# A change to a kernel

A Trainium2 kernel in Tile. Each change is traced through the code before it is run; then its result is given, and at the end why.

## The inputs

From the reference program:

~~~python
D_MODEL = 1024
BATCH = 1
SEQ = 512
DEPTH = 2
N_A = DEPTH // 2
N_B = DEPTH - N_A
DIFF_HEADS = 8
DIFF_HEAD_DIM = 64
DIFF_V_DIM = 2 * DIFF_HEAD_DIM
DIFF_QK_WIDTH = DIFF_HEADS * 2 * DIFF_HEAD_DIM
DIFF_V_WIDTH = DIFF_HEADS * DIFF_V_DIM
MLA_HEADS = 8
MLA_NOPE = 128
MLA_ROPE = 64
MLA_V = 128
Q_LORA = 384
KV_LORA = 256
D_FF = 4 * D_MODEL
ROPE_THETA = 10000.0
EPS = 1e-6
SUBLN_EPS = 1e-5
Q_BLOCK = 128
kernel_name = "yoco_diffattn_mla_hybrid"
_drawn_inputs = setup_inputs
def setup_inputs(seed: int = 0) -> dict:
    key = jax.random.key(seed)
    ks = jax.random.split(key, 24)
    return {
        "x": jax.random.normal(ks[0], (BATCH, SEQ, D_MODEL), jnp.float32),
        "attn_norm_g": _g(ks[1], (DEPTH, D_MODEL)),
        "w_qkv_a": _w(ks[2], (N_A, D_MODEL, 2 * DIFF_QK_WIDTH + DIFF_V_WIDTH), D_MODEL),
        "lambda_q1": 0.1 * jax.random.normal(ks[3], (N_A, DIFF_HEAD_DIM), jnp.float32),
        "lambda_k1": 0.1 * jax.random.normal(ks[4], (N_A, DIFF_HEAD_DIM), jnp.float32),
        "lambda_q2": 0.1 * jax.random.normal(ks[5], (N_A, DIFF_HEAD_DIM), jnp.float32),
        "lambda_k2": 0.1 * jax.random.normal(ks[6], (N_A, DIFF_HEAD_DIM), jnp.float32),
        "subln_g": _g(ks[7], (N_A, DIFF_V_DIM)),
        "w_o_a": _w(ks[8], (N_A, DIFF_V_WIDTH, D_MODEL), DIFF_V_WIDTH),
        "kv_in_norm_g": _g(ks[9], (D_MODEL,)),
        "w_dkv": _w(ks[10], (D_MODEL, KV_LORA + MLA_ROPE), D_MODEL),
        "kv_norm_g": _g(ks[11], (KV_LORA,)),
        "w_ukv": _w(ks[12], (KV_LORA, MLA_HEADS * (MLA_NOPE + MLA_V)), KV_LORA),
        "w_dq": _w(ks[13], (N_B, D_MODEL, Q_LORA), D_MODEL),
        "q_norm_g": _g(ks[14], (N_B, Q_LORA)),
        "w_uq": _w(ks[15], (N_B, Q_LORA, MLA_HEADS * (MLA_NOPE + MLA_ROPE)), Q_LORA),
        "w_o_b": _w(ks[16], (N_B, MLA_HEADS * MLA_V, D_MODEL), MLA_HEADS * MLA_V),
        "mlp_norm_g": _g(ks[17], (DEPTH, D_MODEL)),
        "w_up": _w(ks[18], (DEPTH, D_MODEL, D_FF), D_MODEL),
        "w_down": _w(ks[19], (DEPTH, D_FF, D_MODEL), D_FF),
        "final_norm_g": _g(ks[20], (D_MODEL,)),
    }
def setup_inputs(seed=0):
    import zlib
    import numpy as np
    out = dict(_drawn_inputs(seed))
    spreads = {}
    factors = {'lambda_q1': 2.863,
     'lambda_q2': 8.0,
     'subln_g': 3.788,
     'kv_in_norm_g': 8.0,
     'kv_norm_g': 8.0,
     'q_norm_g': 8.0,
     'mlp_norm_g': 2.678,
     'final_norm_g': 2.941}
    for name, (base, spread) in spreads.items():
        noise = np.random.default_rng([zlib.crc32(name.encode()), seed]).standard_normal(out[name].shape)
        drawn = base * np.exp(spread * noise) if base else spread * noise
        out[name] = __import__('jax').numpy.asarray(drawn.astype(out[name].dtype))
    for name, factor in factors.items():
        out[name] = (out[name] * factor).astype(out[name].dtype)
    return out
~~~

## The kernel

This version passes the check below.

~~~python
import math
from contextlib import ExitStack
import numpy as np
import concourse.bass as bass
import concourse.tile as tile
from concourse import mybir
from concourse._compat import with_exitstack
F32 = mybir.dt.float32
F32R = mybir.dt.float32r
AF = mybir.ActivationFunctionType
ALU = mybir.AluOpType
P = 128
T = 512
NT = T // P
D = 1024
KD = D // P
DFF = 4096
NH = 8
HD = 64
EPS = 1e-6
SUBLN_EPS = 1e-5
LAMBDA_INIT = 0.8 - 0.6 * math.exp(-0.3 * 0)
SCALE_A = HD ** -0.5
SCALE_B = (128 + 64) ** -0.5
MASKED = -1e30
KEY_RESTS = 4
G_ATTN_A, G_ATTN_B, G_MLP_A, G_MLP_B, G_KVIN, G_KV, G_Q, G_SUB = 0, 8, 16, 24, 32, 40, 42, 45
G_ROWS = 46
class Engines:
    class Ordered:
        def __init__(self, owner, engine):
            self.owner, self.engine = owner, engine
        def __getattr__(self, name):
            op = getattr(self.engine, name)
            if not (self.owner.loads_kept if name == "dma_start" else self.owner.kept):
                return op
            def call(*args, **kw):
                return self.owner.tc.keep_in_program_order(op(*args, **kw))
            return call
    def __init__(self, tc):
        self.tc, self.kept, self.loads_kept = tc, False, False
        self.vector, self.scalar, self.tensor, self.gpsimd, self.sync = (
            self.Ordered(self, e) for e in (tc.nc.vector, tc.nc.scalar, tc.nc.tensor, tc.nc.gpsimd, tc.nc.sync))
class Weights:
    RAW, DEPTH = 4, 3
    def __init__(self, nc, pool, size):
        self.nc, self.pool, self.size = nc, pool, size
        self.specs, self.raws, self.parts = [], [], []
        self.taken = self.split = 0
        self.eng = nc.vector
    def add(self, name, shape, loads, beside=False, outs=None, eng=None):
        self.specs.append((name, shape, loads, beside, outs, eng or self.eng))
        return len(self.specs) - 1
    def tile(self, dt, name, tag, shape, bufs):
        n = shape[1] * shape[2]
        assert n <= self.size, (name, shape)
        t = self.pool.tile([P, self.size], dt, name=name, tag=tag, bufs=bufs)
        return t[:, :n].rearrange("p (a b) -> p a b", b=shape[2])
    def load(self, upto, queue=None):
        while len(self.raws) < min(upto, len(self.specs)):
            name, shape, loads, *_ = self.specs[len(self.raws)]
            raw = self.tile(F32, name + "r", "raw", shape, self.RAW)
            for to, src in loads:
                (queue or self.nc.sync).dma_start(raw[to], src)
            self.raws.append(raw)
    def prep_h(self, upto):
        while len(self.parts) < min(upto, len(self.specs)):
            n = len(self.parts)
            self.load(n + 1)
            name, shape, _, beside, outs, eng = self.specs[n]
            h = self.tile(F32R, name + "h", "wh", (P, shape[1], shape[2] * (2 if beside else 1)), self.DEPTH)
            l = h if beside else self.tile(F32R, name + "l", "wl", shape, self.DEPTH)
            for d, v in outs or [(lambda t: t[:, :, :shape[2]], lambda t: t)]:
                self.nc.scalar.copy(d(h), v(self.raws[n]))
            self.parts.append((h, l))
    def prep(self, upto):
        self.prep_h(upto)
        while self.split < min(upto, len(self.specs)):
            n = self.split
            name, shape, _, beside, outs, eng = self.specs[n]
            h, l = self.parts[n]
            to = l[:, :, shape[2]:] if beside else l
            for d, v in outs or [(lambda t: t[:, :, :shape[2]], lambda t: t)]:
                eng.tensor_sub(d(to), v(self.raws[n]), d(h).bitcast(F32))
            self.raws[n] = None
            self.split += 1
            self.load(n + 1 + self.RAW)
    def get(self, n):
        assert n == self.taken, (n, self.taken, self.specs[n][0])
        self.taken += 1
        self.prep(n + 1)
        got, self.parts[n] = self.parts[n], None
        return got
    def ahead(self):
        self.prep(self.taken + 1)
class Filler:
    def __init__(self, jobs):
        self.gen = self.chain(jobs)
        self.left = sum(c for c, _ in jobs)
        self.debt = 0.0
    @staticmethod
    def chain(jobs):
        for _, job in jobs:
            yield from job()
    def pull(self, us):
        self.debt += us
        while self.debt > 0:
            c = next(self.gen, None)
            if c is None:
                self.left = self.debt = 0.0
                return
            self.debt -= c
            self.left -= c
    def drain(self):
        self.pull(1e9)
class Later:
    def __init__(self):
        self.now, self.count, self.due = 0.0, 0, []
    def add(self, us, fn):
        self.count += 1
        self.due.append((self.now + us, self.count, fn))
        self.due.sort(key=lambda d: d[:2])
    def spent(self, us):
        self.now += us
        while self.due and self.due[0][0] <= self.now:
            self.due.pop(0)[2]()
    def flush(self):
        while self.due:
            self.due.pop(0)[2]()
class Weave:
    def __init__(self, later):
        self.active, self.later, self.fill = [], later, None
    def tick(self, share, fill):
        n = max(1, len(self.active))
        for t in list(self.active):
            if next(t, StopIteration) is StopIteration:
                self.active.remove(t)
            else:
                fill.pull(share / n)
        if not self.active:
            fill.pull(share)
    def run(self, tasks, per, fill, marks):
        total, n = fill.left, 0
        self.fill = fill
        while n < len(tasks) * per or self.active:
            if n % per == 0 and n < len(tasks) * per:
                self.active.insert(0, tasks[n // per])
            (n0, us0), (n1, us1) = next(((p, q) for p, q in zip(marks, marks[1:]) if n < q[0]), (marks[-1],) * 2)
            target = us1 if n1 == n0 else us0 + (us1 - us0) * (n + 1 - n0) / (n1 - n0)
            self.tick(max(0.0, target - (total - fill.left)), fill)
            n += 1
        fill.drain()
    def need(self, there):
        while not there():
            if self.fill.left > 0:
                self.fill.pull(3 * PASS * 512)
            else:
                self.later.flush()
def side(jobs, task, every):
    fill = Filler(jobs)
    while next(task, StopIteration) is not StopIteration:
        fill.pull(every)
    fill.drain()
ALL = slice(None)
UNIT = 1152
PASS = 0.000422
POOL, DVE = (lambda nc: nc.gpsimd), (lambda nc: nc.vector)
SPACE = 0.5
OUT_US = (2.3, 2.6)
ROPE_US = (7, 9.0)
AT_TABLES = 3.5
AT_B = (6.5, 10.0)
AT_U = (19.0, 22.0)
AT_C = (29.0, 30.5)
ROPE_E = (DVE, DVE)
W_E = DVE
FIRST_E = ()
FIRST_BE = ()
LAT_E = (DVE, DVE)
KV_TAGS = ("tr", "s")
V0_TAGS = ("o", "s")
QR_TAG = "tr"
OP_TAGS = ("acc", "s", "acc", "s", "acc")
FIRST_A, FIRST_B = 8.0, 6.0
LAG_A = (2, 1, 2, 2)
LAG_B = (1, 1, 2, 2)
LAG_N = (2, 2, 4, 1)
MARKS_A = ((0, 8.0), (56, 104.0), (76, 128.0))
MARKS_B = ((0, 3.0), (24, 22.5), (36, 36.2), (48, 38.0), (70, 54.0))
ORDER_A = (1, 2, 4, 3, 9, 5, 10, 6, 11, 7)
@with_exitstack
def trunk(ctx: ExitStack, tc: tile.TileContext, io: dict, out: bass.AP):
    nc = Engines(tc)
    PSUM = bass.MemoryType.PSUM
    const = ctx.enter_context(tc.tile_pool(name="const", bufs=1))
    wp = ctx.enter_context(tc.tile_pool(name="wp", bufs=1))
    ap = ctx.enter_context(tc.tile_pool(name="ap", bufs=1))
    ps = ctx.enter_context(tc.tile_pool(name="ps", bufs=1, space=PSUM))
    NBIG = 43
    BANKS = {"acc": 3, "s": 2, "tr": 2, "o": 1}
    def big(name, dt=F32):
        return ap.tile([P, T], dt, name=name, tag="big", bufs=NBIG)
    def small(name, n=8):
        return ap.tile([P, n], F32, name=name, tag="small", bufs=48)
    def bank(name, tag):
        return ps.tile([P, T], F32, name=name, tag=tag, bufs=BANKS[tag])
    def xs_set(name):
        t = [[ap.tile([P, 4, T], F32R, name=f"{name}{n}{m}", tag="xs", bufs=4) for m in "hl"] for n in range(2)]
        return t, [tuple(t[c // 4][m][:, c % 4, :] for m in range(2)) for c in range(KD)]
    W = Weights(nc, wp, UNIT)
    later = Later()
    weave = Weave(later)
    def w_view(w, c0, n, k0, nk):
        return w.rearrange("(k p) m -> p k m", p=P)[:, k0:k0 + nk, c0:c0 + n]
    def w_unit(w, c0, n, k0, nk, name, **kw):
        return W.add(name, (P, nk, n), [((ALL,), w_view(w, c0, n, k0, nk))], **kw)
    turned = [(lambda t: t.rearrange("p k (m j z) -> p (k m) j z", z=2, j=HD // 2),
               lambda t: t.rearrange("p k (m z j) -> p (k m) j z", z=2, j=HD // 2))]
    def w_units(w, c0, n, name, k0=0, nk=KD, step=4, **kw):
        return [(w_unit(w, c0, n, k, min(step, k0 + nk - k), f"{name}_{k}", **kw), k - k0, min(step, k0 + nk - k))
                for k in range(k0, k0 + nk, step)]
    def rsqrt_cols(dst, ms, eps, scale=None):
        n = ms.shape[1]
        e = small("rs_e", n)
        if scale is None:
            nc.vector.tensor_scalar_add(e, ms, eps)
        else:
            nc.vector.tensor_scalar(e, ms, scale, eps, op0=ALU.mult, op1=ALU.add)
        nc.gpsimd.tensor_tensor(dst, e, mhalf.to_broadcast([P, n]), op=ALU.pow)
    def transposes(dst, src_of, n=NT):
        for i in range(n):
            nc.tensor.transpose(dst[:, i * P:(i + 1) * P], src_of(i), ident)
    def row_ps(cols, name):
        dst = bank(name + "_ps", "tr")
        transposes(dst, lambda i: cols[:, i:i + 1].to_broadcast([P, P]))
        return dst
    def split_into(h, l, src, scale=None):
        if scale is None:
            nc.scalar.copy(h, src)
            nc.vector.tensor_sub(l, src, h.bitcast(F32))
        else:
            nc.scalar.activation(h, src, AF.Copy, scale=scale)
            nc.vector.scalar_tensor_tensor(l, src, scale, h.bitcast(F32), op0=ALU.mult, op1=ALU.subtract)
    def split(src, name, scale=None, tiles=None):
        h, l = tiles or (big(name + "h", F32R), big(name + "l", F32R))
        split_into(h, l, src, scale)
        return h, l
    def mm3(dst, a, b, start, stop):
        (ah, al), (bh, bl) = a, b
        nc.tensor.matmul(dst, ah, bh, start=start, stop=False)
        nc.tensor.matmul(dst, ah, bl, start=False, stop=False)
        nc.tensor.matmul(dst, al, bh, start=False, stop=stop)
        us = 3 * PASS * max(256, dst.shape[-1])
        later.spent(us)
        return us
    def sub(pair, *idx):
        return tuple(t[idx] for t in pair)
    def square_sum(src, accum, first, eng=POOL):
        if first:
            nc.scalar.activation(accum, src, AF.Square)
        else:
            sq = big("sq")
            nc.scalar.activation(sq, src, AF.Square)
            eng(nc).tensor_add(accum, accum, sq)
    def col_sums(src, dst, name):
        d = bank(name + "ps", "tr")
        for i in range(NT):
            nc.tensor.matmul(d[:, 2 * i:2 * i + 2], src[:, i * P:(i + 1) * P], ones[:, 0:2].bitcast(F32),
                             start=True, stop=True)
        nc.vector.tensor_copy(dst, d[:, 0:2 * NT:2])
    def project(units, xs, name, done, n_m=2):
        nk = sum(n for _, _, n in units)
        def job():
            dsts = [bank(f"{name}_{m}", "acc") for m in range(n_m)]
            for u, k0, n in units:
                w = W.get(u)
                for m in range(n_m):
                    for k in range(n):
                        yield mm3(dsts[m], sub(w, ALL, k, slice(m * P, (m + 1) * P)), xs[k0 + k],
                                  k0 + k == 0, k0 + k == nk - 1)
                        if m == k == 0:
                            W.ahead()
                    if k0 + n == nk:
                        done(m, dsts[m])
        return nk * n_m * 3 * PASS * T, job
    def values(units, wsel, xs, nk, rcol, got, name, tags=("acc", "acc")):
        def job(ws=None):
            if ws is None:
                ws = [(W.get(u), k0, n) for u, k0, n in units]
            for pr in range(2):
                vh, vl = big(f"{name}vh{pr}", F32R), big(f"{name}vl{pr}", F32R)
                dst = bank(f"{name}vps{pr}", tags[pr])
                for ii in range(2):
                    tok = slice((2 * pr + ii) * P, (2 * pr + ii + 1) * P)
                    for w, k0, n in ws:
                        for k in range(n):
                            yield mm3(dst[:, ii * 256:(ii + 1) * 256], sub(xs[k0 + k], ALL, tok),
                                      wsel(w, k), k0 + k == 0, k0 + k == nk - 1)
                for ii in range(2):
                    def part(ii=ii, dst=dst, vh=vh, vl=vl, pr=pr):
                        cols = slice(ii * 256, (ii + 1) * 256)
                        split_into(vh[:, cols], vl[:, cols], dst[:, cols],
                                   None if rcol is None else rcol[:, 2 * pr + ii:2 * pr + ii + 1])
                    later.add(ii * SPACE, part)
                later.add(SPACE, lambda vh=vh, vl=vl: got.append((vh, vl)))
                W.ahead()
        return nk * NT * 3 * PASS * 256, job
    def v_of(got):
        return lambda hh: lambda j: sub(got[j // 2], ALL, slice((j % 2) * 256 + hh * P, (j % 2) * 256 + (hh + 1) * P))
    def out_proj(w, heads, h0, n, finish, name, tags=("acc",)):
        step = 2
        units = [w_unit(w, m * P, step * P, h0, n, f"{name}w{h0}{m}") for m in range(0, KD, step)]
        def job():
            for at, u in enumerate(units):
                wu = W.get(u)
                for m in range(step):
                    c = step * at + m
                    dst = bank(f"{name}{h0}{c}", tags[c % len(tags)])
                    for k in range(n):
                        yield mm3(dst, sub(wu, ALL, k, slice(m * P, (m + 1) * P)), heads[h0 + k], k == 0, k == n - 1)
                        if m == k == 0:
                            W.ahead()
                    nc.vector.tensor_add(res[:, c, :], dst, res[:, c, :])
                    if finish is not None:
                        finish(c)
        return n * KD * 3 * PASS * T, job
    HALVES = (slice(0, HD), slice(HD, P))
    key_heads, keys_read = [], set()
    key_rests = [[const.tile([P, T], F32R, name=f"krest{n}{c}") for c in range(2)] for n in range(KEY_RESTS)]
    for pair in key_rests:
        for c in range(2):
            nc.gpsimd.memset(pair[c][HALVES[1 - c], :].bitcast(F32), 0.0)
    def stack_q(t, name):
        got = [big(f"{name}s{c}", F32R) for c in range(2)]
        def step(c):
            own, other, s = HALVES[c], HALVES[1 - c], got[c]
            nc.scalar.copy(s[own, :], t[own, :])
            nc.vector.tensor_sub(s[other, :], t[own, :], s[own, :].bitcast(F32))
        return got, [lambda: step(0), lambda: step(1)]
    def stack_k(t, name):
        at, old = len(key_heads), key_heads[-len(key_rests):]
        assert at < len(key_rests) or old[0] in keys_read, "the slot's last keys are still to be read"
        got = [[big(f"{name}d{c}", F32R) for c in range(2)], key_rests[at % len(key_rests)]]
        key_heads.append(int(name[1:]))
        def step(c):
            own, other = HALVES[c], HALVES[1 - c]
            s, rest = got[0][c], got[1][c]
            nc.scalar.copy(s[own, :], t[own, :])
            nc.scalar.copy(s[other, :], t[own, :])
            nc.vector.tensor_sub(rest[own, :], t[own, :], s[own, :].bitcast(F32))
        return got, [lambda: step(0), lambda: step(1)]
    def plain(t, name):
        h, l = big(name + "h", F32R), big(name + "l", F32R)
        return (h, l), [lambda: split_into(h, l, t)]
    def mm2(dst, q, k, rest, tok, n, start):
        nc.tensor.matmul(dst, q[:, tok], k[:, :n], start=start, stop=False)
        nc.tensor.matmul(dst, q[:, tok], rest[:, :n], start=False, stop=True)
        later.spent(2 * PASS * max(256, n))
    def rope(src, tabs, got, name, parts=plain):
        cosr, sinr = tabs
        t, sw = big(name + "t"), big(name + "sw")
        def turn():
            ROPE_E[0](nc).tensor_mul(sw, sw, sinr)
        later.add(0, lambda: nc.vector.stream_shuffle(sw, src, [r ^ 1 for r in range(32)]))
        later.add(SPACE, lambda: nc.vector.tensor_mul(t, src, cosr))
        later.add(2 * SPACE, turn)
        later.add(ROPE_US[0], lambda: ROPE_E[1](nc).tensor_add(t, t, sw))
        def done():
            pair, steps = parts(t, name)
            for n, step in enumerate(steps + [lambda: got.append(pair)]):
                later.add(min(n, len(steps) - 1) * SPACE, step)
        later.add(ROPE_US[1], done)
    def tables(rb, name):
        cosr, sinr = big(name + "c"), big(name + "s")
        nc.vector.tensor_mul(cosr, cos0, rb)
        nc.vector.tensor_mul(sinr, sin0, rb)
        return cosr, sinr
    def wait(ticks):
        for _ in range(ticks):
            yield
    def softmax_parts(s, i, scale, total, name):
        n = P * (i + 1)
        st = small(name + "st", 1)
        sm = big(name + "sm")
        nc.vector.tensor_tensor_reduce(
            sm[:, :n], s[:, :n], mask[:, T - n:], -scale, 3e38, ALU.add, ALU.min, st)
        nc.scalar.activation(sm[:, :n], sm[:, :n], AF.Exp, bias=st, scale=-1.0, accum_out=total)
        return sm
    class Head:
        def __init__(self, name, at, quarter, hh):
            self.name, self.at, self.quarter, self.hh = name, at, quarter, hh
            self.o = self.a = None
    def attend(hd, a, i, lag):
        name, gq, ii = hd.name, i // 2, i % 2
        if ii == 0:
            hd.a = [ap.tile([P, 4, 2 * P], F32R, name=f"{name}at{n}{gq}", tag=f"at{n}", bufs=2) for n in "hl"]
        ath, atl = hd.a
        tr = bank(f"{name}tr{i}", "tr")
        transposes(tr, lambda j: a[:, j * P:(j + 1) * P], i + 1)
        cols = (ALL, slice(0, i + 1), slice(ii * P, (ii + 1) * P))
        src = tr[:, :(i + 1) * P].rearrange("p (j q) -> p j q", q=P)
        nc.scalar.copy(ath[cols], src)
        nc.vector.tensor_sub(atl[cols], src, ath[cols].bitcast(F32))
        if ii == 0:
            return
        yield from wait(lag)
        if gq == 0:
            hd.o = bank(name + "o", "o")
        weave.need(lambda: len(hd.quarter.v) == 2)
        vs = hd.quarter.vs(hd.hh)
        for j in range(i + 1):
            lo = P if j == i else 0
            mm3(hd.o[:, gq * 2 * P + lo:(gq + 1) * 2 * P], vs(j), (ath[:, j, lo:], atl[:, j, lo:]), j == 0, j == i)
    def task_a(hd, i, heads):
        name, n, tok = hd.name, P * (i + 1), slice(i * P, (i + 1) * P)
        qt = hd.quarter
        weave.need(lambda: len(qt.qs) > hd.hh and len(qt.ks) > hd.hh)
        q, k = qt.qs[hd.hh], qt.ks[hd.hh]
        if i == 0:
            hd.z = small(name + "z", 4)
        z0, z1 = hd.z[:, i:i + 1], small(name + "z1", 1)
        got = []
        for c in range(2):
            s = bank(f"{name}s{i}{c}", "s")
            mm2(s[:, :n], q[c], k[0][c], k[1][c], tok, n, True)
            got.append(softmax_parts(s, i, SCALE_A, (z0, z1)[c], f"{name}{i}{c}"))
        if i == NT - 1:
            keys_read.add(hd.at)
        yield from wait(LAG_A[1])
        p0, p1 = got
        f = small(name + "f", 1)
        nc.vector.reciprocal(f, z1)
        nc.vector.tensor_scalar(f, f, z0, nlam, op0=ALU.mult, op1=ALU.mult)
        nc.vector.scalar_tensor_tensor(p0[:, :n], p1[:, :n], f, p0[:, :n], op0=ALU.mult, op1=ALU.add)
        yield from wait(LAG_A[2])
        yield from attend(hd, p0, i, LAG_A[3])
        if i < NT - 1:
            return
        yield from wait(LAG_N[0])
        osb = big(name + "osb")
        nc.scalar.copy(osb, hd.o)
        yield from wait(LAG_N[1])
        otok = bank(name + "otok", "tr")
        transposes(otok, lambda j: osb[:, j * P:(j + 1) * P])
        ss, r = small(name + "ss", 4), small(name + "r", 4)
        junk = big(name + "junk")
        for j in range(NT):
            cols = slice(j * P, (j + 1) * P)
            nc.scalar.activation(junk[:, cols], otok[:, cols], AF.Square, accum_out=ss[:, j:j + 1])
        e = small(name + "e", 4)
        nc.vector.scalar_tensor_tensor(e, hd.z, SUBLN_EPS, hd.z, op0=ALU.mult, op1=ALU.mult)
        nc.vector.scalar_tensor_tensor(e, ss, 1.0 / P, e, op0=ALU.mult, op1=ALU.add)
        nc.gpsimd.tensor_tensor(r, e, mhalf.to_broadcast([P, 4]), op=ALU.pow)
        yield from wait(LAG_N[2] + LAG_N[3])
        rbo = row_ps(r, name + "rb")
        nc.vector.scalar_tensor_tensor(osb, osb, gsub, rbo, op0=ALU.mult, op1=ALU.mult)
        heads[hd.at] = split(osb, name + "on")
    def task_b(hd, i, heads):
        name, n, tok = hd.name, P * (i + 1), slice(i * P, (i + 1) * P)
        qt = hd.quarter
        weave.need(lambda: len(qt.qs) > hd.hh and len(qt.ks) > hd.hh and qt.qr and krs)
        s = bank(f"{name}s{i}", "s")
        mm3(s[:, :n], sub(qt.qs[hd.hh], ALL, tok), sub(qt.ks[hd.hh], ALL, slice(0, n)), True, False)
        mm2(s[:, :n], qt.qr[0][hd.hh], *krs[0], tok, n, False)
        tot, rcp = small(name + "tot", 1), small(name + "rc", 1)
        p = softmax_parts(s, i, SCALE_B, tot, f"{name}{i}")
        yield from wait(LAG_B[1])
        nc.vector.reciprocal(rcp, tot)
        nc.vector.tensor_scalar_mul(p[:, :n], p[:, :n], rcp)
        yield from wait(LAG_B[2])
        yield from attend(hd, p, i, LAG_B[3])
        if i == NT - 1:
            yield from wait(LAG_N[0])
            heads[hd.at] = split(hd.o, name + "on")
    w_qkv = io["w_qkv_a"].rearrange("o d m -> (o d) m")
    w_oa = io["w_o_a"].rearrange("o d m -> (o d) m")
    w_dkv, w_ukv = io["w_dkv"], io["w_ukv"]
    w_dq = io["w_dq"].rearrange("o d m -> (o d) m")
    w_uq = io["w_uq"].rearrange("o d m -> (o d) m")
    w_ob = io["w_o_b"].rearrange("o d m -> (o d) m")
    class Quarter:
        def __init__(self):
            self.qs, self.ks, self.v = [], [], []
            self.vs = v_of(self.v)
            self.qr = []
    xs_a, xs_m0, xs_q, xs_kv, xs_m1 = [], [], [], [], []
    rt, heads_a, heads_b = [], [None] * NH, [None] * NH
    r0 = small("r0", 4)
    def v_job(qt):
        pieces = [(lambda t, k=k: t[:, k:k + 2, :256],) * 2 for k in (0, 2)] if qt == 0 else None
        return values(w_units(w_qkv, 2 * D + 256 * qt, 256, f"wv{qt}", outs=pieces), lambda w, k: sub(w, ALL, k),
                      xs_a, KD, r0, quarters_a[qt].v, f"va{qt}")
    def qk_jobs(h):
        q = quarters_a[h // 2]
        return [project(w_units(w_qkv, at + P * h, P, f"w{nm}{h}", step=KD, outs=turned), xs_a, f"{nm}{h}",
                        lambda m, dst, nm=nm, got=got, parts=parts: rope(dst, rt, got, f"{nm}{h}", parts), n_m=1)
                for at, nm, got, parts in ((0, "q", q.qs, stack_q), (D, "k", q.ks, stack_k))]
    def split_for(xm, gi, ssq):
        def finish(c):
            split_into(*xm[c], res[:, c, :], g(gi + c))
            square_sum(res[:, c, :], ssq[0], c == 0)
        return finish
    ssq_m0, ssq_b, ssq_m1 = [], [], []
    W.eng = W_E(nc)
    quarters_a = [Quarter() for _ in range(4)]
    first_a = [v_job(0)]
    first_a += qk_jobs(0)
    fill_a = []
    for n in ORDER_A:
        fill_a += qk_jobs(n) if n < NH else [v_job(n - NH)]
    for u, e in enumerate(FIRST_E):
        W.specs[u] = W.specs[u][:-1] + (e(nc),)
    fill_a.append(out_proj(w_oa, heads_a, 0, 4, None, "oa"))
    W.eng = nc.vector
    last_a = [out_proj(w_oa, heads_a, 4, 4, split_for(xs_m0, G_MLP_A, ssq_m0), "oa", OP_TAGS)]
    r2b = []
    def hidden(w_up, xs, half, hid, name):
        def done(m, dst):
            a = big(name + "a")
            nc.scalar.activation(a, dst, AF.Relu)
            nc.vector.tensor_mul(a, dst, a)
            hid.append(split(a, name + "h", tiles=key_rests[len(hid)] if len(hid) < len(key_rests) else None))
        return [project(w_units(w_up, half * 2048 + mp * 256, 256, f"{name}u{half}{mp}"), xs, f"{name}u{half}{mp}", done)
                for mp in range(8)]
    def down_features(w_dn, hid, half, finish, name):
        def done(mp, m, dst):
            c = 2 * mp + m
            t = big(name + "t")
            nc.vector.tensor_mul(t, dst, r2b[0])
            (nc.gpsimd if half == 0 else nc.vector).tensor_add(res[:, c, :], res[:, c, :], t)
            if finish is not None:
                finish(c)
        return [project(w_units(w_dn, mp * 256, 256, f"{name}d{half}{mp}", k0=16 * half, nk=16), hid, f"{name}d{half}{mp}",
                        lambda m, dst, mp=mp: done(mp, m, dst)) for mp in range(4)]
    def finish_b(c):
        split_into(*xs_q[c], res[:, c, :], g(G_ATTN_B + c))
        xs_kv.append(split(res[:, c, :], f"xkv{c}", g(G_KVIN + c)))
        square_sum(res[:, c, :], ssq_b[0], c == 0)
    hid0 = [[], []]
    up0, down0 = [None, None], [None, None]
    for half in range(2):
        up0[half] = hidden(io["w_up"][0], xs_m0, half, hid0[half], "m0")
        down0[half] = down_features(io["w_down"][0], hid0[half], half, finish_b if half else None, "m0")
    us, cs, raw_u, raw_c = [], [], [], []
    spare_pairs = list(key_rests)
    ssq_u, ssq_c = [], []
    krs, tkq = [], {}
    def raw_latent(to, gains, ssq):
        def done(m, dst):
            t = big(f"lat{gains}{m}")
            nc.scalar.activation(t, dst, AF.Copy, scale=g(gains + m))
            to.append(t)
            square_sum(dst, ssq[0], m == 0, LAT_E[1])
        return done
    dq = project(w_units(w_dq, 0, 384, "wdq", step=3), xs_q, "dq", raw_latent(raw_u, G_Q, ssq_u), n_m=3)
    dkv = project(w_units(w_dkv, 0, 256, "wdkv"), xs_kv, "dkv", raw_latent(raw_c, G_KV, ssq_c))
    kr_u = w_unit(w_dkv, 256, HD, 0, KD, "wkr", beside=True,
                  outs=[(lambda t: t[:, :, :HD].rearrange("p k (j z) -> p k j z", z=2),
                         lambda t: t.rearrange("p k (z j) -> p k j z", z=2))])
    def kr_done(dst):
        lo, kr = big("krlo"), big("kr")
        nc.scalar.copy(lo[0:HD, :], dst[HD:P, :])
        nc.vector.tensor_add(kr[0:HD, :], dst[0:HD, :], lo[0:HD, :])
        nc.scalar.copy(kr[HD:P, :], kr[0:HD, :])
        rope(kr, tkq["k"], krs, "kr")
    def kr_job():
        w, _ = W.get(kr_u)
        dst = bank("kr_ps", "acc")
        for k in range(KD):
            xh, xl = xs_kv[k]
            if k:
                nc.tensor.matmul(dst[0:HD, :], w[:, k, 0:HD], xl, start=False, stop=False)
            nc.tensor.matmul(dst, w[:, k, :], xh, start=k == 0, stop=k == KD - 1)
            if k == 0:
                nc.tensor.matmul(dst[0:HD, :], w[:, k, 0:HD], xl, start=False, stop=False)
            later.spent(2 * PASS * T)
            yield 2 * PASS * T
            if k == 0:
                W.ahead()
        kr_done(dst)
    krj = (2 * KD * PASS * T, kr_job)
    def kvq_jobs(qt):
        q = Quarter()
        def pairs(w, k, at):
            return sub(w, ALL, k, slice(at, at + P))
        def heads_mul(kind, units, sel, xin, nk, got, nm):
            def job():
                w = W.get(units)
                for hh in range(2):
                    dst = bank(f"{nm}{qt}{hh}", KV_TAGS[hh % len(KV_TAGS)] if qt == 0 else "acc")
                    for k in range(nk):
                        yield mm3(dst, pairs(w, k, sel(hh)), xin[k], k == 0, k == nk - 1)
                    if hh == 0:
                        W.ahead()
                    got.append(split(dst, f"{nm}{qt}{hh}"))
                if kind == "q":
                    dst = bank(f"qr{qt}", QR_TAG if qt == 0 else "acc")
                    for k in range(nk):
                        yield mm3(dst, pairs(w, k, 2 * P), xin[k], k == 0, k == nk - 1)
                    rope(dst, (cos0, sin0), q.qr, f"qr{qt}", stack_q)
                else:
                    w4 = tuple(t.rearrange("p k (h m) -> p k h m", h=2) for t in w)
                    _, v = values(None, lambda w, k: sub(w, ALL, k, ALL, slice(P, 2 * P)), xin, nk, None, q.v, f"vb{qt}", V0_TAGS if qt == 0 else ("acc", "acc"))
                    yield from v([(w4, 0, nk)])
            return (2 * nk + (nk if kind == "q" else nk * 2)) * 3 * PASS * T, job
        outs = [
            (lambda t: t[:, :, 0:2 * P].rearrange("p k (h m) -> p k h m", h=2),
             lambda t: t.rearrange("p k (h m) -> p k h m", h=2)[:, :, :, 0:P]),
        ] + [
            (lambda t, h=h: t[:, :, 2 * P + h * HD:2 * P + (h + 1) * HD].rearrange("p k (j z) -> p k j z", z=2),
             lambda t, h=h: t[:, :, h * (P + HD) + P:(h + 1) * (P + HD)].rearrange("p k (z j) -> p k j z", z=2))
            for h in range(2)
        ]
        uq = w_unit(w_uq, 384 * qt, 384, 0, 3, f"wuq{qt}", outs=outs)
        ukv = w_unit(w_ukv, 512 * qt, 512, 0, 2, f"wukv{qt}")
        return q, [heads_mul("q", uq, lambda hh: hh * P, us, 3, q.qs, "qn"),
                   heads_mul("kv", ukv, lambda hh: hh * 2 * P, cs, 2, q.ks, "kn")]
    W.eng = W_E(nc)
    quarters_b, fill_b = [], []
    n_first_b = len(W.specs)
    q, first_b = kvq_jobs(0)
    quarters_b.append(q)
    for qt in range(3):
        q, js = kvq_jobs(qt + 1)
        quarters_b.append(q)
        fill_b += js
    for u, e in enumerate(FIRST_BE):
        W.specs[n_first_b + u] = W.specs[n_first_b + u][:-1] + (e(nc),)
    fill_b.append(out_proj(w_ob, heads_b, 0, 4, None, "ob"))
    W.eng = nc.vector
    last_b = [out_proj(w_ob, heads_b, 4, 4, split_for(xs_m1, G_MLP_B, ssq_m1), "ob", OP_TAGS)]
    hid1 = [[], []]
    r2c = small("r2c", 4)
    rtok = []
    fss = const.tile([P, NT, 2], F32, name="fss")
    fr = const.tile([P, NT], F32, name="fr")
    out_d = out.rearrange("o (i p) d -> (o i) p d", p=P)
    def down_tokens(w_dn, hid, half, fc, last):
        units = [(w_unit(w_dn, fc * T, T, 16 * half + k, 2, f"m1d{half}{fc}_{k}"), k) for k in range(0, 16, 2)]
        tags = ("s", "s", "tr", "tr") if (half + fc) % 2 else ("acc", "acc", "acc", "o")
        late = 2 if last else 0
        def job():
            dsts = [bank(f"m1d{half}{fc}{i}", t) for i, t in enumerate(tags)]
            def mul(i, w, k):
                for kk in range(2):
                    yield mm3(dsts[i], sub(hid[k + kk], ALL, slice(i * P, (i + 1) * P)), sub(w, ALL, kk),
                              k + kk == 0, k + kk == 15)
            for u, k in units[:8 - late]:
                w = W.get(u)
                for i in range(NT):
                    yield from mul(i, w, k)
                    if i == 1:
                        W.ahead()
                    if k == 14:
                        token_done(i, dsts[i], half, fc)
            ws = [(W.get(u), k) for u, k in units[8 - late:]]
            for i in range(NT if late else 0):
                for w, k in ws:
                    yield from mul(i, w, k)
                token_done(i, dsts[i], half, fc)
        return 16 * NT * 3 * PASS * T, job
    def token_done(i, dst, half, fc):
        t = rtok[i][fc]
        nc.vector.scalar_tensor_tensor(t, dst, r2c[:, i:i + 1], t, op0=ALU.mult, op1=ALU.add)
        if half == 0:
            return
        junk = big("fjunk")
        nc.scalar.activation(junk, t, AF.Square, accum_out=fss[:, i, fc:fc + 1])
        if fc == 0:
            nc.gpsimd.tensor_mul(t, t, gfin[0][:, :T])
            nc.vector.tensor_scalar(fss[:, i, 0:1], fss[:, i, 0:1], 1.0 / D, EPS, op0=ALU.mult, op1=ALU.add)
            return
        e, f = small("fe", 1), fr[:, i:i + 1]
        nc.vector.tensor_scalar(e, fss[:, i, 1:2], 1.0 / D, fss[:, i, 0:1], op0=ALU.mult, op1=ALU.add)
        nc.gpsimd.tensor_tensor(f, e, mhalf, op=ALU.pow)
        def out_first():
            o0 = rtok[i][0]
            nc.scalar.activation(o0, o0, AF.Copy, scale=f)
            nc.scalar.dma_start(out_d[i][:, :T], o0)
        def out_second():
            nc.vector.scalar_tensor_tensor(t, t, f, gfin[0][:, T:], op0=ALU.mult, op1=ALU.mult)
            nc.sync.dma_start(out_d[i][:, T:], t)
        later.add(OUT_US[0], out_first)
        later.add(OUT_US[1], out_second)
    up1, down1 = [None, None], [None, None]
    for half in range(2):
        up1[half] = hidden(io["w_up"][1], xs_m1, half, hid1[half], "m1")
        down1[half] = [down_tokens(io["w_down"][1], hid1[half], half, fc, half == 1 and fc == 1) for fc in range(2)]
    x_d = io["x"].rearrange("o (i p) d -> (o i) p d", p=P)
    xt = [[big(f"xt{i}{n}") for n in range(2)] for i in range(NT)]
    def load_x(i, eng):
        for n in range(2):
            eng.dma_start(xt[i][n], x_d[i][:, n * T:(n + 1) * T])
    ident = const.tile([P, P], F32, name="ident")
    gcol = const.tile([P, G_ROWS], F32, name="gcol")
    cos0 = const.tile([P, T], F32, name="cos0")
    sin0 = const.tile([P, T], F32, name="sin0")
    mask = const.tile([P, T], F32, name="mask")
    lam4 = const.tile([P, 4, HD], F32, name="lam4")
    gfin = []
    def gain_rows(eng, to, *names):
        at = 0
        for name, n in names:
            src = io[name]
            if len(src.shape) == 2:
                src = src.rearrange("l d -> (l d)")
            eng.dma_start(to[at:at + n, :], src.rearrange("(r p) -> r p", p=P))
            at += n
    def gain_cols(rows, n, at):
        gps = bank(f"gps{at}", "o")
        nc.tensor.transpose(gps[:, :n], rows, ident[:n, :n])
        nc.scalar.copy(gcol[:, at:at + n], gps[:, :n])
    def g(i):
        return gcol[:, i:i + 1]
    grow_attn = const.tile([16, P], F32, name="grow_attn")
    grow_rest = const.tile([G_ROWS - 16, P], F32, name="grow_rest")
    nc.loads_kept = True
    load_x(0, nc.sync)
    W.load(1)
    nc.scalar.dma_start(ident, io["c_ident"])
    gain_rows(nc.scalar, grow_attn, ("attn_norm_g", 16))
    def more_loads():
        held = const.tile([1, 1], F32, name="held")
        nc.sync.dma_start(held, gcol[0:1, 0:1])
        W.load(2, nc.scalar)
        for i in range(1, NT):
            load_x(i, nc.sync)
        W.load(4)
        nc.sync.dma_start(cos0, io["c_cos"])
        nc.sync.dma_start(sin0, io["c_sin"])
        gain_rows(nc.sync, grow_rest, ("mlp_norm_g", 16), ("kv_in_norm_g", 8), ("kv_norm_g", 2), ("q_norm_g", 3),
                  ("subln_g", 1))
        nc.loads_kept = False
    def late_loads():
        nc.sync.dma_start(mask, io["c_mask"])
        for n, name in enumerate(("lambda_q1", "lambda_k1", "lambda_q2", "lambda_k2")):
            nc.sync.dma_start(lam4[:, n, :], io[name].broadcast_to([P, HD]))
    mhalf = const.tile([P, 1], F32, name="mhalf")
    nc.kept = True
    nc.vector.memset(mhalf, -0.5)
    ones = const.tile([P, P], F32R, name="ones")
    nc.vector.memset(ones.bitcast(F32), 1.0)
    lexp = const.tile([P, 2], F32, name="lexp")
    nc.scalar.activation(lexp[:, 0:1], mhalf, AF.Exp)
    gain_cols(grow_attn, 16, G_ATTN_A)
    more_loads()
    res = const.tile([P, KD, T], F32, name="res")
    xa, pairs_a = xs_set("xa")
    xs_a += pairs_a
    ss0 = small("ss0", 8)
    def turn_x(i):
        tok = slice(i * P, (i + 1) * P)
        trs = [bank(f"xT{i}{n}", "s" if i % 2 else "tr") for n in range(2)]
        for n in range(2):
            transposes(trs[n], lambda c: xt[i][n][:, c * P:(c + 1) * P])
        yield
        tr4 = [t.rearrange("p (c q) -> p c q", q=P) for t in trs]
        x4 = [big(f"x32{i}{n}").rearrange("p (c q) -> p c q", q=P) for n in range(2)]
        for n in range(2):
            gains = gcol[:, G_ATTN_A + 4 * n:G_ATTN_A + 4 * n + 4]
            nc.vector.tensor_mul(x4[n], tr4[n], gains.unsqueeze(2).to_broadcast([P, 4, P]))
        for n in range(2):
            h, l = xa[n]
            nc.scalar.copy(h[:, :, tok], x4[n])
            nc.vector.tensor_sub(l[:, :, tok], x4[n], h[:, :, tok].bitcast(F32))
            if i == 0:
                W.prep(1)
        yield
        for n in range(2):
            nc.scalar.copy(res[:, 4 * n:4 * n + 4, tok], tr4[n])
        yield
    def sum_x(i):
        junk = big(f"junk{i}")
        for n in range(2):
            nc.scalar.activation(junk, xt[i][n], AF.Square, accum_out=ss0[:, 2 * i + n:2 * i + n + 1])
        if i % 2:
            ms = small("ms0", 2)
            nc.vector.tensor_add(ms, ss0[:, 2 * i - 2:2 * i + 2:2], ss0[:, 2 * i - 1:2 * i + 2:2])
            rsqrt_cols(r0[:, i - 1:i + 1], ms, EPS, 1.0 / D)
    fill = Filler(first_a)
    v_tile = first_a[0][0] / NT
    turns = [turn_x(i) for i in range(NT)]
    for i in range(NT):
        next(turns[i])
        next(turns[i])
        if i == 0:
            fill.pull(0.45 * v_tile)
            late_loads()
        next(turns[i])
        if i:
            fill.pull((0.5 if i == 1 else 1.0) * v_tile)
            sum_x(i - 1)
    W.prep(3)
    sum_x(NT - 1)
    gain_cols(grow_rest, G_ROWS - 16, 16)
    lprod = const.tile([P, 2, HD], F32, name="lprod")
    lsum = const.tile([P, 2], F32, name="lsum")
    nc.vector.tensor_mul(lprod, lam4[:, 0::2, :], lam4[:, 1::2, :])
    nc.vector.reduce_sum(lsum, lprod, axis=mybir.AxisListType.X)
    nc.scalar.activation(lexp, lsum, AF.Exp)
    nlam = const.tile([P, 1], F32, name="nlam")
    nc.vector.tensor_sub(nlam, lexp[:, 1:2], lexp[:, 0:1])
    nc.vector.tensor_scalar_add(nlam, nlam, -LAMBDA_INIT)
    gsub = const.tile([P, 1], F32, name="gsub")
    nc.vector.tensor_scalar_mul(gsub, g(G_SUB), 1.0 - LAMBDA_INIT)
    fill.pull(v_tile)
    nc.kept = False
    fill.pull(AT_TABLES)
    rt += tables(row_ps(r0, "rb0"), "ta")
    fill.drain()
    tasks = [task_a(hd, i, heads_a) for hd in (Head(f"a{h}", h, quarters_a[h // 2], h % 2) for h in range(NH))
             for i in range(NT)]
    fill = Filler(fill_a)
    fill.pull(FIRST_A)
    weave.run(tasks, LAG_A[0], fill, MARKS_A)
    _, pairs_m = xs_set("xm")
    xs_m0 += pairs_m
    ssq_m0.append(big("ssq_m0"))
    Filler(last_a).drain()
    def mlp_scale(ssq, r2, name):
        ssc, r = small(name + "ssc", 4), small(name + "r", 4)
        col_sums(ssq, ssc, name + "cs")
        rsqrt_cols(r, ssc, EPS, 1.0 / D)
        nc.vector.tensor_mul(r2, r, r)
        yield
    def scale0():
        yield
        pair = split(ssq_m0[0], "m0cs")
        yield
        sums = bank("m0sums", "tr")
        for n, part in enumerate(pair):
            nc.tensor.matmul(sums, ones, part, start=n == 0, stop=n == 1)
        t = big("m0r2b")
        nc.vector.tensor_scalar(t, sums, 1.0 / D, EPS, op0=ALU.mult, op1=ALU.add)
        nc.vector.reciprocal(t, t)
        r2b.append(t)
    side(up0[0], scale0(), 10.0)
    Filler(down0[0] + up0[1]).drain()
    _, pairs_q = xs_set("xq")
    xs_q += pairs_q
    ssq_b.append(big("ssq_b"))
    Filler(down0[1]).drain()
    rB, r2B = small("rB", 4), small("r2B", 4)
    ssq_u.append(big("ssq_u"))
    ssq_c.append(big("ssq_c"))
    def scale_b():
        s = small("bssc", 4)
        col_sums(ssq_b[0], s, "csb")
        rsqrt_cols(rB, s, EPS, 1.0 / D)
        nc.vector.tensor_mul(r2B, rB, rB)
        yield
        tkq["k"] = tables(row_ps(rB, "rbB"), "tk")
    def latent(raw, to, ssq, n, name):
        t, r = small(name + "s", 4), small(name + "r", 4)
        col_sums(ssq[0], t, name + "cs")
        nc.vector.tensor_mul(t, t, r2B)
        rsqrt_cols(r, t, EPS, 1.0 / n)
        nc.vector.tensor_mul(r, r, rB)
        yield
        row = big(name + "rbs")
        nc.scalar.copy(row, row_ps(r, name + "rb"))
        for m, x in enumerate(raw):
            LAT_E[0](nc).tensor_mul(x, x, row)
            to.append(split(x, f"{name}{m}", tiles=spare_pairs.pop(0) if spare_pairs else None))
    def stages(gen, *at):
        for us in at:
            later.add(us, lambda: next(gen, None))
    stages(scale_b(), *AT_B)
    stages(latent(raw_u, us, ssq_u, 384, "lq"), *AT_U)
    stages(latent(raw_c, cs, ssq_c, 256, "lc"), *AT_C)
    Filler([dq, dkv, krj] + first_b).drain()
    tasks = [task_b(hd, i, heads_b) for hd in (Head(f"b{h}", h, quarters_b[h // 2], h % 2) for h in range(NH))
             for i in range(NT)]
    fill = Filler(fill_b)
    fill.pull(FIRST_B)
    weave.run(tasks, LAG_B[0], fill, MARKS_B)
    _, pairs_m = xs_set("xn")
    xs_m1 += pairs_m
    ssq_m1.append(big("ssq_m1"))
    Filler(last_b).drain()
    def scale1():
        yield
        yield from mlp_scale(ssq_m1[0], r2c, "m1")
        for i in range(NT):
            rtok.append([big(f"rt{i}{n}") for n in range(2)])
            for n in range(2):
                tr = bank(f"rT{i}{n}", "tr")
                transposes(tr, lambda c: res[:, 4 * n + c, i * P:(i + 1) * P])
                nc.scalar.copy(rtok[i][n], tr)
                yield
    side(up1[0], scale1(), 4.0)
    gfin.append(ap.tile([P, D], F32, name="gfin", tag="atl", bufs=2))
    nc.sync.dma_start(gfin[0], io["final_norm_g"].rearrange("(o d) -> o d", o=1).broadcast_to([P, D]))
    Filler(down1[0] + up1[1] + down1[1][:1]).drain()
    nc.kept = True
    Filler(down1[1][1:]).drain()
    later.flush()
_INS = [
    "x", "attn_norm_g", "w_qkv_a", "lambda_q1", "lambda_k1", "lambda_q2", "lambda_k2", "subln_g", "w_o_a",
    "kv_in_norm_g", "w_dkv", "kv_norm_g", "w_ukv", "w_dq", "q_norm_g", "w_uq", "w_o_b",
    "mlp_norm_g", "w_up", "w_down", "final_norm_g",
]
def _constants():
    f = np.float32
    pos = np.arange(T, dtype=f)
    inv = (f(10000.0) ** (-np.arange(0, HD, 2, dtype=f) / f(HD))).astype(f)
    ang = (pos[:, None] * inv[None, :]).astype(f)
    cos, sin = np.cos(ang).astype(f).T, np.sin(ang).astype(f).T
    mask = np.zeros((P, T), f)
    mask[:, T - P:] = np.where(np.arange(P)[None, :] <= np.arange(P)[:, None], f(0), f(MASKED))
    return {
        "c_ident": np.eye(P, dtype=f),
        "c_cos": np.ascontiguousarray(np.tile(np.repeat(cos, 2, axis=0), (2, 1))),
        "c_sin": np.ascontiguousarray(np.tile(np.stack([-sin, sin], axis=1).reshape(HD, T), (2, 1))),
        "c_mask": mask,
    }
def kernel(**inputs):
    import concourse.bacc as bacc
    from concourse.bass_utils import run_bass_kernel_spmd
    nc = bacc.Bacc("TRN2", target_bir_lowering=False, num_devices=1, dynamic_dma_scratch_size=1024)
    arrays, io = {}, {}
    given = {n: np.ascontiguousarray(inputs[n]) for n in _INS}
    given.update(_constants())
    for name, a in given.items():
        arrays[f"in_{name}"] = a
        io[name] = nc.dram_tensor(f"in_{name}", a.shape, mybir.dt.from_np(a.dtype), kind="ExternalInput").ap()
    out = nc.dram_tensor("out", (1, T, D), F32, kind="ExternalOutput").ap()
    with tile.TileContext(nc) as tc:
        trunk(tc, io, out)
    r = run_bass_kernel_spmd(nc, [arrays], core_ids=[0])
    return r.results[0]["out"]
~~~

## The check

Each version is built for the chip and then run in the instruction-level simulator with its race detector on. The run must end, and the outputs must be finite and agree with the reference within bounds. A version can fail by a data race, a semaphore race, a deadlock, NaN or inf, wrong values, a read of memory that it has not written, or a refusal by the build. The simulator fills memory that was never written with NaN and refuses most reads of bytes that still belong to an earlier tile. Tile gives a tile its slot at its first write; tiles of one tag take their slots in the order in which the code first writes them, while other ready work may be reordered; a deadlock over slots is found when the kernel is built.

## Change 1, to the kernel above

~~~diff
--- before.py
+++ after.py
@@ -787,11 +787,14 @@
             fill.pull(0.45 * v_tile)
             late_loads()
         next(turns[i])
-        if i:
-            fill.pull((0.5 if i == 1 else 1.0) * v_tile)
-            sum_x(i - 1)
+        if i == 1:
+            fill.pull(0.55 * v_tile)
+        elif i == 2:
+            fill.pull(0.85 * v_tile)
     W.prep(3)
-    sum_x(NT - 1)
+    for i in range(NT):
+        sum_x(i)
+    fill.pull(1.15 * v_tile)
     gain_cols(grow_rest, G_ROWS - 16, 16)
     lprod = const.tile([P, 2, HD], F32, name="lprod")
     lsum = const.tile([P, 2], F32, name="lsum")
~~~

### Trace

1. The diff, hunk by hunk.
- Loop body: `if i: fill.pull(...); sum_x(i - 1)` becomes a pull of 0.55 v_tile at i=1, 0.85 at i=2 and none at i=3. It moves matmuls into the "acc" bank and `W` work.
- After `W.prep(3)`: all four `sum_x(i)` run together, then `fill.pull(1.15 * v_tile)`. Touched by `sum_x`: `xt`, `junk{i}` (tag "big"), `ss0`, `ms0` and `rs_e` (tag "small"), `mhalf` and `r0`. Shapes and tags do not change.

2. Amounts pulled. `values` yields once per `mm3` on 256 columns: 3*0.000422*256 = 0.324 us. A v_tile is 8 yields (2.59 us). The cumulative pulls were 0.45, 0.95, 1.95, 2.95 and then 3.95. They are now 0.45, 1.0, 1.85, then 3.0 after the loop, then 4.0 with the surviving `fill.pull(v_tile)`. In yields: 4, 8, 15, 24, 32, with one extra possible where rounding leaves a positive debt.

3. Does a pull read `xs_a` tokens not yet written? `tok` is tile 2*pr+ii. The first trip, 4 yields, reads tokens 0..127, written by `h[:, :, tok]` and `l[:, :, tok]` in turn 0's second step. At i=1, 8 or 9 yields touch tile 0 and perhaps tile 1, and turn 1 has run all three steps. At i=2, 15 yields stay in tiles 0 and 1. The 1.15 pull reaches tile 2, possibly one yield of tile 3, and all four turns are complete. Every operand is written earlier in the code.

4. Is `r0` read before `sum_x` writes it? `part` reads `rcol[:, 2*pr+ii:...]`. It is registered only after both tiles of a pair, on the generator's resumption after yield 16, and the first one fires in the next `later.spent`. By the end of i=2 only 15 yields have run, so even one rounding extra gives 16 with no registration. The next pull comes after `for i in range(NT): sum_x(i)`. There `rsqrt_cols(r0[:, i - 1:i + 1], ...)` writes columns 0:2 at i=1 and 2:4 at i=3. Closed, for `row_ps(r0, "rb0")` too.

5. `sum_x` internals. For i=0 it writes `ss0` columns 0 and 1; i=1 writes 2 and 3, then adds 0:4:2 and 1:4:2. For i=3 the slices are 4:8:2 and 5:8:2, all written. `xt` was loaded in `load_x`; `mhalf` was set before. The extra life of `xt` matters for slots: at most 8 xt + 8 x32 + 4 junk + 4 v tiles = 24 "big" tiles against `NBIG = 43`. No wait on a future reader arises.

6. Weights. Formerly the 17th yield's resumption ran `W.ahead()`, so `prep(3)` happened there and the explicit `W.prep(3)` found nothing to do. Now the explicit call does it after 15 yields. Does this overfill "wh"? Units 0 and 1 are held by `ws`; unit 2 takes the third of `DEPTH = 3` slots. It then calls `load(2+1+4)`: raw 6 takes the slot of raw 2, whose copy and subtract have just been written. The later `W.ahead()` has taken=2, so its prep(3) is a no-op. Unit 3 waits for `prep(4)` inside wq0, after every value matmul. The assertion `n == self.taken` still sees 0, 1, 2.

7. PSUM. Turn 3 uses tag "s", whose earlier tiles from turn 1 were fully read by its third `next`. Values hold only "acc". `gain_cols` uses "o". Two value groups share a bank in disjoint columns, one after the other; the Trainium skill's PSUM page says a new first matmul clears bits, not data, so the finished group stays intact. The order within that job is unchanged.

8. Does the extra 0.05 v_tile make `rope` run before `rt` is filled? Unpacking `cosr, sinr = tabs` on an empty list would fail. Values take 32 yields; `AT_TABLES` 3.5 us at 0.648 us per yield gives about 6 of wq0's 8. `done` runs only after the eighth, and `rt += tables(...)` precedes the drain. Closed.

9. Kept program order covers every moved instruction, since `nc.kept = False` still follows. Each wait points to earlier code, so no cycle appears. `gsub` and `nlam` still follow `gain_cols` and `late_loads`.

10. Weighing: the riskiest access is `part` reading `r0` in the 1.15 pull; the `sum_x` loop directly before that pull closes it. Arithmetic is unchanged, and no fault was found. The forecast is a pass.

Verdict before the run: it passes the check (chance of passing: 95 in 100).

### Result

The version passed the check. It also gave the right result on a Trainium2 chip.

## Why change 1 passed

A near version read memory that it had not written, or went out of bounds:

~~~text
RuntimeError: Attempt to read data for sbuf tensor r0_83 (id: 14) accessed memory that's uninitialized
~~~

From that version to this one:

~~~diff
--- before.py
+++ after.py
@@ -791,9 +791,9 @@
             fill.pull(0.55 * v_tile)
         elif i == 2:
-            fill.pull(1.0 * v_tile)
+            fill.pull(0.85 * v_tile)
     W.prep(3)
     for i in range(NT):
         sum_x(i)
-    fill.pull(v_tile)
+    fill.pull(1.15 * v_tile)
     gain_cols(grow_rest, G_ROWS - 16, 16)
     lprod = const.tile([P, 2, HD], F32, name="lprod")
~~~

`part` in `values` reads `r0` through `rcol[:, 2 * pr + ii:...]`, so its code must follow the `sum_x` that writes that column. `part` is registered when the generator resumes after yield 16, and the `later.spent` of the next matmul fires the first one. The version pulls 0.45, 0.55 and 0.85 of a `v_tile` (8 yields) in the loop: 14.8 yields' worth, so 15. Yield 17 falls in `fill.pull(1.15 * v_tile)`, after `sum_x` has run for all four tiles.

The near version pulled 0.45, 0.55 and 1.0: exactly 16 yields before any `sum_x`. `while self.debt > 0` takes a 17th if rounding leaves a trace of debt. The message names `r0_83` as read uninitialized. That fits the 17th yield; the rounding residue, and column 0 as the one read, are likely rather than shown.

The starting kernel pulled 1.95, also 16 yields but 0.4 of a yield short of the debt boundary, and then ran `sum_x(1)`, which writes `r0[:, 0:2]`, before the next pull. The deciding rule comes from the code (`pull`, `Later`) and the message. The result states a right answer on the chip too.

The trace in hindsight. Step 4 decided it: 15 yields by the end of i=2, `part` only after yield 16, `sum_x` before the next pull. The recount agrees: 14.8 yields' worth gives 15 whether 8 or 9 had run before, so no rounding extra can arise there.

Step 9 is false in "Kept program order covers every moved instruction": the load that `W.prep(3)` now issues through `self.load(n + 1 + self.RAW)` is a `dma_start`, and `more_loads` has already set `nc.loads_kept = False`. The compute instructions are kept; nothing fails by it.

The result settles the doubts over weight slots and the `rt` unpacking.

To carry over. When statistics are moved later than a filler that pulls work by cost, count the yields up to the deferred read, and keep the pull clear of an exact yield boundary, where rounding can release one more.
